# A change to a kernel

A Trainium2 kernel in Tile for eight cores. Each change is traced through the code before it is run; then its result is given, and at the end why.

## The inputs

From the reference program:

~~~python
D_MODEL = 1024
BATCH = 1
SEQ = 512
DEPTH = 1
PLE_DIM = 256
EPS = 1e-6
SSD_HEADDIM = 64
SSD_INNER = D_MODEL
SSD_HEADS = SSD_INNER // SSD_HEADDIM
SSD_GROUPS = 2
SSD_STATE = 128
SSD_CONV = 4
SSD_CHUNK = 128
SSD_CONV_CH = SSD_INNER + 2 * SSD_GROUPS * SSD_STATE
CONF_CH = D_MODEL
CONF_KERNEL = 31
OFF_XBC = SSD_INNER
OFF_DT = OFF_XBC + SSD_CONV_CH
OFF_GLU = OFF_DT + SSD_HEADS
OFF_GATE = OFF_GLU + 2 * CONF_CH
N_IN = OFF_GATE + 2 * D_MODEL
N_GROUPS = 4
EXPERTS_PER_GROUP = 8
N_EXPERTS = N_GROUPS * EXPERTS_PER_GROUP
TOP_K = 2
D_EXPERT = 512
MOE_BLOCK = 256
kernel_name = 'hybrid_ssd_conformer_hmoe_block'
~~~

The reference program's inputs, by name, type and shape, before any split over the cores:

~~~text
x: bfloat16 [1, 512, 1024]
p: bfloat16 [1, 1, 512, 256]
norm_mix_g: bfloat16 [1, 1024]
w_in: bfloat16 [1, 1024, 6672]
ssd_conv_w: bfloat16 [1, 4, 1536]
ssd_conv_b: bfloat16 [1, 1536]
ssd_dt_bias: bfloat16 [1, 16]
ssd_a_log: bfloat16 [1, 16]
ssd_d: bfloat16 [1, 16]
ssd_norm_g: bfloat16 [1, 1024]
w_ssd_out: bfloat16 [1, 1024, 1024]
conf_dw_w: bfloat16 [1, 31, 1024]
conf_dw_b: bfloat16 [1, 1024]
conf_ln_g: bfloat16 [1, 1024]
conf_ln_b: bfloat16 [1, 1024]
w_conf_out: bfloat16 [1, 1024, 1024]
w_o: bfloat16 [1, 1024, 1024]
norm_ffn_g: bfloat16 [1, 1024]
router_group_w: bfloat16 [1, 1024, 4]
router_group_b: bfloat16 [1, 4]
router_expert_w: bfloat16 [1, 1024, 32]
router_expert_b: bfloat16 [1, 32]
expert_w_gate: bfloat16 [1, 32, 1024, 512]
expert_w_up: bfloat16 [1, 32, 1024, 512]
expert_w_down: bfloat16 [1, 32, 512, 1024]
norm_ple_g: bfloat16 [1, 1024]
w_ple_gate: bfloat16 [1, 1024, 1024]
w_ple_proj: bfloat16 [1, 256, 1024]
final_norm_g: bfloat16 [1024]
~~~

## The kernel

This version passes the check below. Parts that the changes do not touch are left out, as marked.

~~~python
from contextlib import ExitStack
import numpy as np
import concourse.bass as bass
from concourse import mybir
from concourse.libnrt import ArmIdentity
from concourse.replica_groups import get_dma_mask_from_physical
BF = mybir.dt.bfloat16
F16 = mybir.dt.float16
F32 = mybir.dt.float32
I32 = mybir.dt.int32
U32 = mybir.dt.uint32
AF = mybir.ActivationFunctionType
OP = mybir.AluOpType
AX = mybir.AxisListType
SH = ("core_a", "core_b", "hbm")
EPS = 1e-6
CAP = 96
SX = 2.0 ** -6
SC = 2.0 ** -4
SY = 2.0 ** -8
NE = 4
PIECES = [(0, 2), (2, 2), (4, 2), (6, 1), (7, 1)]
ORDER = [0, 3, 1, 2]
ARMS = 512
NTH = -(-512 // CAP) - 1
NPE, NDV, NPO = 24, 6, 1
def input_shard_spec():
    return {
        "p": (None, None, SH, None),
        "expert_w_gate": (None, SH, None, None),
        "expert_w_up": (None, SH, None, None),
        "expert_w_down": (None, SH, None, None),
    }
def kernel(tc, ins, outs):
    nc = tc.nc
    V, A, P, T, S = nc.vector, nc.scalar, nc.gpsimd, nc.tensor, nc.sync
    GR = [list(range(8))]
    with ExitStack() as es:
# ... lines 39 to 41 left out
        SZ = {BF: 2, F16: 2, F32: 4, I32: 4, U32: 4}
        def al(name, shape, dt, at=None):
            n = SZ[dt]
            for s in shape[1:]:
                n *= s
            n = (n + 31) // 32 * 32
            if at is None:
                off = cur[0]
                cur[0] += n
            else:
                off = at[0]
                at[0] += n
            return sb.tile(shape, dt, name=name, offset=off)
        def acc(name="acc"):
            return ps.tile([128, 512], F32, name=name, tag="acc", bufs=4)
        def tpt(dt, name="tp"):
            return ps.tile([128, 1024], dt, name=name, tag="tp", bufs=2)
        def smt(name="sm"):
            return ps.tile([128, 512], F32, name=name, tag="sm", bufs=2)
# ... lines 61 to 67 left out
        U = [al(f"U{i}", [128, 4, 512], F16) for i in range(2)]
        UG = al("UG", [128, 4, 32], F16)
# ... lines 70 to 75 left out
        fsrc = [al(f"fsrc{i}", [64, 256], BF) for i in range(4)]
        idb = al("idb", [128, 128], BF)
        idh = al("idh", [128, 128], F16)
        id32 = al("id32", [128, 128], F32)
# ... lines 80 to 90 left out
        vrow = al("vrow", [8, 128], BF)
        vrow2 = al("vrow2", [48, 128], BF)
        vecs = al("vecs", [128, 56], F32)
        crow = al("crow", [32, 128], BF)
        crow2 = al("crow2", [25, 128], BF)
        cvec = al("cvec", [128, 32], F32)
        svec = al("svec", [128, 25], F32)
        gexp = al("gexp", [128, 6, 8, 64], BF)
# ... lines 99 to 120 left out
        NW = ["ga", "gb", "xs", "z"]
# ... lines 122 to 141 left out
        E = al("E", [128, 4, 2, 128], F16)
# ... lines 143 to 169 left out
        ytmp = al("ytmp", [128, 512], F32)
        cvh = al("cvh", [128, 31], F32)
        rbp = al("rbp", [128, 516], F32)
        rbc = rbp[:, 4:516]
# ... lines 174 to 181 left out
        ) as cc:
# ... lines 183 to 189 left out
            def sel(out, src, pat, op, base, cm):
                P.affine_select(out=out[:], in_=src[:], pattern=pat, compare_op=op, fill=0.0, base=base, channel_multiplier=cm)
            sel(idb, onb, [[1, 128]], OP.is_equal, 0, -1)
            sel(id32, on32, [[1, 128]], OP.is_equal, 0, -1)
            sel(tri32, on32, [[1, 128]], OP.is_ge, 0, -1)
# ... lines 195 to 207 left out
            D = S.dma_start
# ... lines 209 to 213 left out
            col = {
                "z": pid * 128, "xs": pid * 128 + 1024,
                "ga": pid * 128 + 2576, "gb": pid * 128 + 3600,
            }
            bulk = []
            def chain(d, depth):
                if len(bulk) >= depth:
                    tc.add_manual_dep(d.ins, bulk[-depth].ins.name, mybir.DependencyInfo(mybir.DependencyClass.Sync, mybir.DependencyReason.DATA), reason="throttle")
                bulk.append(d)
            depth = [4]
            def ld(out, in_):
                chain(S.dma_start(out=out, in_=in_), depth[0])
            def lw(n):
                chain(D(out=win[n][:], in_=w[:, :, bass.ds(col[n], 128)]), 6)
            pidp = P.partition_id()
            Q = P.dma_start
            Q(out=crow[0:31, :], in_=ins["conf_dw_w"][0][:, bass.ds(pidp * 128, 128)])
            Q(out=crow[31:32, :], in_=ins["conf_dw_b"][0:1, bass.ds(pidp * 128, 128)])
            Q(out=dtb[:], in_=ins["ssd_dt_bias"][0:1, bass.ds(pidp * 2, 2)].to_broadcast([128, 2]))
            Q(out=alog[:], in_=ins["ssd_a_log"][0:1, bass.ds(pidp * 2, 2)].to_broadcast([128, 2]))
            Q(out=crow2[0:4, :], in_=ins["ssd_conv_w"][0][:, bass.ds(pidp * 128, 128)])
            Q(out=crow2[20:21, :], in_=ins["ssd_conv_b"][0:1, bass.ds(pidp * 128, 128)])
            Q(out=crow2[21:25, :], in_=ins["ssd_conv_b"][0, 1024:1536].rearrange("(b c) -> b c", c=128))
            lw("xs")
            D(out=wdt[:], in_=w[:, :, bass.ds(pid * 2 + 2560, 2)])
            lw("gb")
            for b in range(4):
                D(out=crow2[4 + b * 4:8 + b * 4, :], in_=ins["ssd_conv_w"][0][:, 1024 + b * 128:1152 + b * 128])
            lw("ga")
            for hh in range(2):
                chain(D(out=wbc[:, hh * 4:hh * 4 + 4, :], in_=w[:, hh * 4:hh * 4 + 4, 2048:2560]), 6)
            lw("z")
            for h in range(2):
# ... lines 247 to 250 left out
            def kv(ap):
                return ap.rearrange("(k p) n -> p k n", p=128)
            for wt, n in [(wco, "w_conf_out"), (wso, "w_ssd_out"), (woo, "w_o")]:
                for hh in range(8):
                    ld(wt[:, hh:hh + 1, :], kv(ins[n][0])[:, hh:hh + 1, :])
            ld(wrb[:, :, 0:4], kv(ins["router_group_w"][0]))
            ld(wrb[:, :, 8:40], kv(ins["router_expert_w"][0]))
            def lexp(e, tl):
                for tt, n, kk in zip(tl, ["expert_w_gate", "expert_w_up", "expert_w_down"], [8, 8, 4]):
                    src = kv(ins[n][0, e])
                    for hh in range(4):
                        sl = slice(hh * kk // 4, (hh + 1) * kk // 4)
                        ld(tt[:, sl, :], src[:, sl, :])
            lexp(0, wexp[0])
            def after(b, a):
                tc.add_manual_dep(b.ins, a.ins.name, mybir.DependencyInfo(mybir.DependencyClass.Sync, mybir.DependencyReason.DATA), reason="order")
            def pw_half(out, in_):
                return P.tensor_tensor(out, in_, half[0:in_.shape[0], 0:in_.shape[1]], OP.pow)
            wsrc_ = [wsrc[:]]
            wu_ = acc("wu")
            def warm(n, dep=None):
                for i in range(n):
                    wi = T.matmul(wu_[:], lhsT=idb[:], rhs=wsrc_[0], start=True, stop=True)
                    if dep is not None:
                        after(wi, dep)
                        dep = None
            warm(4)
            pv = acc("pv")
            pvb = pv[:].bitcast(BF)
            T.transpose(pvb[:, 0:8], vrow[:], idb[0:8, 0:8])
            A.copy(vecs[:, 0:8], pvb[:, 0:8])
            def stat(t):
                if t % 2 == 0:
                    return A.activation(jnk[:], xt[t], AF.Square, scale=1.0 / 32.0, accum_out=ss[:, t:t + 1])
                return V.scalar_tensor_tensor(jnk2[:], xt[t], 1.0 / 1024.0, xt[t], OP.mult, OP.mult, accum_out=ss[:, t:t + 1])
            xp = [ps.tile([128, 1024], BF, name="xp", tag=("tp", "sm")[i // 2], bufs=2) for i in range(4)]
            for t in range(4):
                if t < 2:
                    stat(t)
                for k in range(8):
                    T.transpose(xp[k // 2][:, (k % 2) * 512 + t * 128:(k % 2) * 512 + (t + 1) * 128], xt[t][:, k * 128:(k + 1) * 128], idb[:])
            for k in range(8):
                src = xp[k // 2][:, (k % 2) * 512:(k % 2) * 512 + 512]
                if k % 2:
                    uv = V.tensor_scalar(uT[k], src, vecs[:, k:k + 1], None, OP.mult)
                else:
                    ua = A.activation(uT[k], src, AF.Copy, scale=vecs[:, k:k + 1])
            st2 = stat(2)
            after(st2, ua)
            after(stat(3), uv)
            P.tensor_scalar(ss[:], ss[:], EPS, None, OP.add)
            pwx = pw_half(rst[:], ss[:])
            def pd(out, in_):
                after(P.dma_start(out=out, in_=in_), pwx)
            for i, n in enumerate(["ssd_norm_g", "conf_ln_g", "conf_ln_b"]):
                pd(out=vrow2[i * 8:(i + 1) * 8, :], in_=ins[n][0].rearrange("(c p) -> c p", p=128))
            for i, n in enumerate(["norm_ffn_g", "norm_ple_g"]):
                pd(out=vrow2[24 + i * 8:32 + i * 8, :], in_=ins[n][0].rearrange("(c p) -> c p", p=128))
            pd(out=vrow2[40:48, :], in_=ins["final_norm_g"].rearrange("(c p) -> c p", p=128))
            small = [
                (rbias[:, 0:4], ins["router_group_b"][0:1, :].to_broadcast([64, 4])),
                (rbias[:, 8:40], ins["router_expert_b"][0:1, :].to_broadcast([64, 32])),
            ]
            for o_, i_ in small:
                pd(out=o_, in_=i_)
            V.tensor_copy(rsh[:], rst[:])
            V.tensor_tensor(rsl[:], rst[:], rsh[:], OP.subtract)
            V.memset(onm[:], 1.0 / 1024.0)
            P.tensor_copy(idh[:], id32[:])
            P.tensor_scalar(trs[:], tri32[:], SC, None, OP.mult)
            P.tensor_copy(iotac[:], iotaci[:])
            P.tensor_copy(iota32[:], iota32i[:])
            pc = smt()
            pcb = pc[:].bitcast(BF)
            T.transpose(pcb[:, 0:32], crow[:], idb[0:32, 0:32])
            A.copy(cvec[:], pcb[:, 0:32])
            A.activation(cvh[:], cvec[:, 0:31], AF.Copy, scale=0.5)
            eai = A.activation(ea[:], alog[:], AF.Exp)
            after(eai, st2)
            lastm = [None]
            def proj(names, dep=None):
                o = {n: acc() for n in names}
                for k in range(8):
                    for n in names:
                        mi = T.matmul(o[n][:], lhsT=win[n][:, k, :], rhs=uT[k], start=(k == 0), stop=(k == 7))
                        lastm[0] = mi
                        if dep is not None:
                            after(mi, dep)
                            dep = None
                return o
            dgc0 = []
            for k in range(NPE):
                if k % 5 > 2:
                    di = P.tensor_scalar(dgc[:, k, :], idb[:], cvh[:, k:k + 1], None, OP.mult)
                else:
                    di = A.activation(dgc[:, k, :], idb[:], AF.Copy, scale=cvh[:, k:k + 1])
                dgc0.append(di)
            o1 = proj(["xs"])
            dps = smt()
            for t in range(4):
                for k in range(8):
                    T.matmul(dps[:, t * 2:t * 2 + 2], lhsT=uT[k][:, t * 128:(t + 1) * 128], rhs=wdt[:, k, :], start=(k == 0), stop=(k == 7))
            o2 = proj(["gb"], lastm[0])
            rb = acc("rb")
            for t in range(4):
                for part in (rsh, rsl):
                    T.matmul(rb[:, t * 128:(t + 1) * 128], lhsT=part[:, t:t + 1].to_broadcast([128, 128]), rhs=idb[:], start=(part is rsh), stop=(part is rsl))
            rbi = A.copy(rbc, rb[:])
            V.tensor_tensor(xpad[:, 3:515], o1["xs"][:], rbc, OP.mult)
            V.tensor_tensor(dtp[:], dps[:, 0:8].rearrange("p (c h) -> p c h", h=2), rst[:].unsqueeze(2).to_broadcast([128, 4, 2]), OP.mult)
            V.tensor_tensor(dtp[:], dtp[:], dtb[:].unsqueeze(1).to_broadcast([128, 4, 2]), OP.add)
            A.activation(dtv[:], dtp[:], AF.Softplus)
            V.scalar_tensor_tensor(dta[:], dtv[:], -1.0, ea[:].unsqueeze(1).to_broadcast([128, 4, 2]), OP.mult, OP.mult)
            V.tensor_scalar(dtsc[:], dtv[:], SX, None, OP.mult)
            V.tensor_scalar(dskf[:], dsk[:], SX * SC, None, OP.mult)
            dfl = dta[:].rearrange("p c h -> p (c h)")
            V.tensor_copy(dth[:], dfl)
            V.tensor_tensor(dtl[:], dfl, dth[:], OP.subtract)
            sp = smt()
            T.matmul(sp[:, 0:8], lhsT=trib[:], rhs=dth[:], start=True, stop=False)
            T.matmul(sp[:, 0:8], lhsT=trib[:], rhs=dtl[:], start=False, stop=True)
            V.tensor_copy(acol[:], sp[:, 0:8])
            for cp in range(2):
                sg = ps.tile([128, 512], F32, name="acs", tag="tp", bufs=2)
                for j in range(4):
                    for part in (dth, dtl):
                        T.matmul(sg[:, j * 128:(j + 1) * 128], lhsT=part[:, cp * 4 + j:cp * 4 + j + 1].to_broadcast([128, 128]), rhs=trib[:], start=(part is dth), stop=(part is dtl))
                for j in range(4):
                    sgi = V.tensor_scalar(sgm[:, cp * 4 + j, :], sg[:, j * 128:(j + 1) * 128], acol[:, cp * 4 + j:cp * 4 + j + 1], 0.0, OP.subtract, OP.min)
                sv = sg[:].rearrange("p (c h l) -> p c h l", c=2, h=2)
                A.activation(cdec[:, cp * 2:cp * 2 + 2].unsqueeze(3), sv[:, :, :, 127:128], AF.Exp)
                if cp == 0:
                    A.activation(Ea[:, 0], sv[:, 1], AF.Exp)
                else:
                    A.activation(Ea[:, 1:3], sv, AF.Exp)
                last_exp = A.activation(E[:, cp * 2:cp * 2 + 2, :, :], sgm[:, cp * 4:cp * 4 + 4].rearrange("p (c h) l -> p c h l", h=2), AF.Exp)
            for k, di in enumerate(dgc0):
                after(di, last_exp if k % 5 <= 2 else pwx)
            o2.update(proj(["ga"]))
            V.tensor_tensor(raw[:], o2["gb"][:], rbc, OP.mult)
            thi = A.activation(thg[:], raw[:], AF.Tanh, scale=0.5)
            for k in range(8, NPE):
                if k % 5 <= 2:
                    after(dgc0[k], thi)
            V.tensor_tensor(gar[:], o2["ga"][:], rbc, OP.mult)
            V.scalar_tensor_tensor(gpad[:, 30:542], thg[:], 1.0, gar[:], OP.add, OP.mult)
            pc2 = smt()
            pcb2 = pc2[:].bitcast(BF)
            T.transpose(pcb2[:, 0:25], crow2[:], idb[0:25, 0:25])
            V.tensor_copy(svec[:], pcb2[:, 0:25])
            for k in range(4):
                V.tensor_scalar(dgs[:, k, :], idb[:], svec[:, k:k + 1], None, OP.mult)
            bcp = acc("bcp")
            bcpv = bcp[:, 0:268].rearrange("p (b t) -> p b t", b=4)
            for b in range(4):
                for k in range(8):
                    T.matmul(bcpv[:, b], lhsT=wbc[:, k, b * 128:(b + 1) * 128], rhs=uTp[k][:, bass.ds(pidT * 64 + 1, 67)], start=(k == 0), stop=(k == 7))
            def tap(eng, dst, k, first):
                if first:
                    eng.tensor_scalar(dst[:], gpad[:, k:k + 512], cvh[:, k:k + 1], None, OP.mult)
                else:
                    eng.scalar_tensor_tensor(dst[:], gpad[:, k:k + 512], cvh[:, k:k + 1], dst[:], OP.mult, OP.add)
            for k in range(NPE + NDV, 31):
                tap(P, cvp, k, k == NPE + NDV)
            after(V.tensor_tensor(bcr[:, :, 0:67], bcpv, rbp[:, bass.ds(pidv * 64 + 1, 67)].unsqueeze(1).to_broadcast([128, 4, 67]), OP.mult), sgi)
            for b in range(4):
                V.tensor_scalar(bcv[:, b], bcr[:, b, 0:64], svec[:, 4 + b * 4:5 + b * 4], None, OP.mult)
                for k in range(1, 4):
                    V.scalar_tensor_tensor(bcv[:, b], bcr[:, b, k:k + 64], svec[:, 4 + b * 4 + k:5 + b * 4 + k], bcv[:, b], OP.mult, OP.add)
            cv = acc("cv")
            for k in range(4):
                T.matmul(cv[:], lhsT=dgs[:, k, :], rhs=xpad[:, k:k + 512], start=(k == 0), stop=(k == 3))
            for b in range(4):
                sil = A.activation(sendB[:, b % 2 * 4:b % 2 * 4 + 4, b // 2, :], bcv[:, b].unsqueeze(1).to_broadcast([128, 4, 64]), AF.Silu, bias=svec[:, 21 + b:22 + b])
                after(sil, last_exp)
            inc = cc.remote_dma_broadcast_einops(recvB[:], sendB[:], remote_sem=sB, rearrange="R p S k f -> S p k R f")
            cc.wait_inc(sB, inc, acquire=[recvB[:]])
            after(A.activation(xsT[:], cv[:], AF.Silu, bias=svec[:, 20:21]), last_exp)
            o4 = proj(["z"])
            A.copy(raw[:], o4["z"][:])
            P.tensor_tensor(raw[:], raw[:], rbc, OP.mult)
            after(A.activation(sz[:], raw[:], AF.Silu), last_exp)
            cvc = acc("cvc")
            def conv(lo, hi):
                for k in range(lo, hi):
                    T.matmul(cvc[:], lhsT=dgc[:, k, :], rhs=gpad[:, k:k + 512], start=(k == 0), stop=(k == NPE - 1))
            def gate(i):
                og = proj([("g1", "g2")[i]])
                r = (raw, thg)[i]
                A.copy(r[:], og[("g1", "g2")[i]][:])
                P.tensor_tensor(r[:], r[:], rbc, OP.mult)
                gti = A.activation(sendG[:, :, i, :], r[:].rearrange("p (s t) -> p s t", s=8), AF.Tanh, scale=0.5)
                return gti
            pv2_ = tpt(BF)
            T.transpose(pv2_[:, 0:48], vrow2[:], idb[0:48, 0:48])
            A.copy(vecs[:, 8:56], pv2_[:, 0:48])
            for i, r in enumerate([1, 4, 5, 6, 2, 3]):
                P.tensor_copy(gexp[:, i], vecs[:, r * 8:r * 8 + 8].unsqueeze(2).to_broadcast([128, 8, 64]))
            tpx = tpt(BF)
            for k in range(8):
                T.transpose(tpx[:, k * 64:(k + 1) * 64], xown[:, k * 128:(k + 1) * 128], idb[0:64, 0:64])
            A.copy(xTo[:].rearrange("p c t -> p (c t)"), tpx[:, 0:512])
            tpp = tpt(BF)
            for k in range(2):
                T.transpose(tpp[:, k * 64:(k + 1) * 64], pown[:, k * 128:(k + 1) * 128], idb[0:64, 0:64])
            A.copy(pT[:].rearrange("p c t -> p (c t)"), tpp[:, 0:128])
            conv(0, NPE // 2)
            BT, CT = [recvB[:, i].rearrange("p r f -> p (r f)") for i in range(2)]
            tx = tpt(F16)
            for c in range(4):
                T.transpose(tx[:, c * 128:(c + 1) * 128], xsT[:, c * 128:(c + 1) * 128], idh[:])
            V.tensor_tensor(
                xdt[:].rearrange("p c h q -> p (c h) q"), tx[:, 0:512].rearrange("p (j q) -> p j q", q=64),
                dtsc[:].rearrange("p c h -> p (c h)").unsqueeze(2).to_broadcast([128, 8, 64]), OP.mult)
            V.tensor_tensor(
                xde[:].rearrange("p c h q -> p (c h) q"), xdt[:].rearrange("p c h q -> p (c h) q"),
                E[:, :, :, 127:128].rearrange("p c h o -> p (c h) o").to_broadcast([128, 8, 64]), OP.mult)
            conv(NPE // 2, NPE)
            for k in range(NPE, NPE + NDV):
                tap(V, cvd, k, k == NPE)
            V.tensor_tensor(cvd[:], cvd[:], cvp[:], OP.add)
            V.scalar_tensor_tensor(sendC[:].rearrange("p s t -> p (s t)"), cvc[:], cvec[:, 31:32], cvd[:], OP.add, OP.add)
            inc = cc.remote_dma_broadcast_einops(recvC[:], sendC[:], remote_sem=sC, rearrange="R p S f -> S p R f")
            cc.wait_inc(sC, inc, acquire=[recvC[:]])
            tb = tpt(F16)
            for c in range(3):
                T.transpose(tb[:, c * 128:(c + 1) * 128], BT[:, c * 128:(c + 1) * 128], idh[:])
            A.copy(Bt[:, 0:3, :], tb[:, 0:384].rearrange("p (c n) -> p c n", c=3))
            cb = acc("cb")
            for c in range(4):
                T.matmul(cb[:, c * 128:(c + 1) * 128], lhsT=BT[:, c * 128:(c + 1) * 128], rhs=CT[:, c * 128:(c + 1) * 128], start=True, stop=True)
            V.tensor_tensor(cbm[:], cb[:].rearrange("p (c l) -> p c l", c=4), trs[:].unsqueeze(1).to_broadcast([128, 4, 128]), OP.mult)
            for h in range(2):
                V.tensor_tensor(Mm[:, :, h, :], E[:, :, h, :], cbm[:], OP.mult)
                V.scalar_tensor_tensor(Ct[:, :, h, :], Ea[:, :, h, :], SC, CT[:, 128:512].rearrange("p (c l) -> p c l", c=3), OP.mult, OP.mult)
            gate(0)
            st = smt()
            for c in range(3):
                T.matmul(st[:, c * 128:(c + 1) * 128], lhsT=Bt[:, c, :], rhs=xde[:, c].rearrange("p h q -> p (h q)"), start=True, stop=True)
            V.tensor_copy(stf[:, 0, :], st[:, 0:128])
            for c in range(1, 3):
                for h in range(2):
                    hs = slice(h * 64, h * 64 + 64)
                    V.scalar_tensor_tensor(stf[:, c, hs], stf[:, c - 1, hs], cdec[:, c, h:h + 1], st[:, c * 128 + h * 64:c * 128 + h * 64 + 64], OP.mult, OP.add)
            V.tensor_copy(prevs[:], stf[:])
            yy = [ry[0]]
            F = lambda n, dt=F32, shape=None: al(n, shape or [128, 8, 64], dt, at=yy)
            xc = F("xc"); xg = F("xg"); xc2 = F("xc2", BF); tln = F("tln"); cact = F("cact", F16)
            ysq = F("ysq", BF); yg = F("yg", F16)
            gs1 = F("gs1"); m1 = F("m1"); m2 = F("m2"); mix = F("mix", F16)
            assert yy[0] - ry[0] <= 20480 + 512
            yy = [ry[0]]
            hg = F("hg"); hg16 = F("hg16", F16); hsq = F("hsq", BF)
            yy = [ry[0]]
            xe = F("xe", F16, [128, 8, 3, 128]); Sel = F("Sel", F16, [128, 4, 3, 128]); SelT = F("SelT", F16, [128, 3, 512])
            hgt = F("hgt", F16, [128, 4, CAP]); hdn = F("hdn", BF, [128, 4, CAP])
            hgt2 = F("hgt2", F16, [128, 4, CAP]); hdn2 = F("hdn2", BF, [128, 4, CAP])
            yex = F("yex", F16, [128, 3, 1024])
            e1_at = yy[0]
            yy = [ry[0]]
            h2 = F("h2"); h2g = F("h2g", BF); h2s = F("h2s", BF); pv2 = F("pv2", F32, [64, 1]); pr2 = F("pr2", F32, [64, 1]); pd = F("pd", F32, [64, 64]); pbs = F("pbs", F32, [128, 64])
            lg2 = F("lg2"); tg2 = F("tg2"); h3 = F("h3"); h3g = F("h3g", BF); h3s = F("h3s", BF)
            rt3 = F("rt3", F32, [64, 1]); rr3 = F("rr3", F32, [64, 1])
            assert yy[0] <= e1_at
            yy = [e1_at]
            for e in ORDER[1:3]:
                wexp.update({e: (F(f"wg{e}", BF, [128, 8, 512]), F(f"wu{e}", BF, [128, 8, 512]), F(f"wd{e}", BF, [128, 4, 1024]))})
                lexp(e, wexp[e])
                if e == ORDER[1]:
                    late = len(bulk) - 7
            hT = F("hT")
# ... lines 522 to 546 left out
            def rstd_col(sq, eps, v, r, name, dep=None):
                t = smt(name)
                for k in range(8):
                    ri = T.matmul(t[0:64, 0:1], lhsT=sq[:, k, :], rhs=onm[:, 0:1], start=(k == 0), stop=(k == 7))
                    if dep is not None:
                        after(ri, dep)
                        dep = None
                lnl[:] = [ri]
# ... lines 555 to 559 left out
            def bc_row(r, name, inst=False):
                b = smt(name + "b")
                bi = T.matmul(b[:, 0:64], lhsT=r[:, 0:1].to_broadcast([64, 128]), rhs=id32[0:64, 0:64], start=True, stop=True)
                return (b[:, 0:64], bi) if inst else b[:, 0:64]
            def rstd_row(sq, eps, v, r, name, dep=None):
                rstd_col(sq, eps, v, r, name, dep)
                return bc_row(r, name)
            def bc(ap, n):
                return ap.unsqueeze(1).to_broadcast([128, n, 64])
            lg = gate(1)
            mn = smt("mn")
            for k in range(8):
                mni = T.matmul(mn[:, 0:64], lhsT=onm[:], rhs=recvC[:, k, :], start=(k == 0), stop=(k == 7))
# ... lines 573 to 575 left out
            xgi = V.tensor_tensor(xg[:], xc[:], gexp[:, 4], OP.mult)
            after(lg, xci)
            yp = acc("yp")
            for c in range(4):
                for h in range(2):
                    o = yp[h * 64:(h + 1) * 64, c * 128:(c + 1) * 128]
                    ypi = T.matmul(o, lhsT=xdt[:, c, h, :], rhs=Mm[:, c, h, :], start=True, stop=(c == 0))
                    if c == h == 0:
                        after(ypi, mni)
                    if c:
                        ypi = T.matmul(o, lhsT=prevs[:, c - 1, h * 64:(h + 1) * 64], rhs=Ct[:, c - 1, h, :], start=False, stop=True)
# ... lines 587 to 589 left out
            cc.wait_inc(sY, inc, acquire=[recvY[:]])
            after(xgi, syi)
            rstd_col(xc2, 0, lnv, lnr, "ln")
            after(lg, lnl[1])
            wu_ = acc("wu")
            wsrc_[0] = gpad[:, 30:542]
# ... lines 596 to 604 left out
            V.tensor_tensor(yg[:], recvY[:], gexp[:, 0], OP.mult)
            after(A.activation(ysq[:], recvY[:], AF.Square), cai)
            mmi = []
            def mm64s(wt, rhs, name):
                ts = [acc(name) for hf in range(2)]
                for kh in range(2):
                    for hf in range(2):
                        for d in range(4):
                            for k in range(kh * 4, kh * 4 + 4):
                                T.matmul(ts[hf][:, d * 64:(d + 1) * 64], lhsT=wt[:, k, (hf * 4 + d) * 128:(hf * 4 + d + 1) * 128], rhs=rhs[:, k, :], start=(k == 0 and d == 0), stop=(k == 7 and d == 3))
                return [t[:, 0:256].rearrange("p (c t) -> p c t", c=4) for t in ts]
            def mm64(wt, rhs, name, nk=8, mid=None):
                o = []
                for hf in range(2):
                    t = acc(name)
                    for d in range(4):
                        for k in range(nk):
                            mmi[:] = [T.matmul(t[:, d * 64:(d + 1) * 64], lhsT=wt[:, k, (hf * 4 + d) * 128:(hf * 4 + d + 1) * 128], rhs=rhs[:, k, :], start=(k == 0), stop=(k == nk - 1))]
                            if hf == 1 and d == 1 and k == 0 and mid is not None:
                                after(mmi[0], lnl[0])
                    if hf == 0 and mid is not None:
                        mid()
                    o.append(t[:, 0:256].rearrange("p (c t) -> p c t", c=4))
                return o
            def gate_(i):
                return recvG[:, i * 4:i * 4 + 4].rearrange("p r g f -> p (r g) f")
            yc = mm64(wco, cact, "yc", mid=lambda: after(P.tensor_copy(wr[:], wrb[:]), rstd_col(ysq, 1, yv, yr, "yss", mmi[0])))
            lmm = [mmi[0]]
            after(A.activation(emask[96:128, 0, 3:4], half[96:128, 0:1], AF.Exp, scale=0.0), lnl[1])
            yb, ybi = bc_row(yr, "yss", True)
            after(ybi, lmm[0])
            ys = mm64(wso, yg, "ys")
            for i, q in enumerate(H2):
                V.scalar_tensor_tensor(m2[:, q], gate_(1)[:, q], 1.0, yc[i], OP.add, OP.mult)
            V.scalar_tensor_tensor(gs1[:], gate_(0), 1.0, bc(yb, 8), OP.add, OP.mult)
            for i, q in enumerate(H2):
                m1i = V.tensor_tensor(m1[:, q], ys[i], gs1[:, q], OP.mult)
                if i:
                    after(m1i, mxi)
                mxi = V.tensor_tensor(mix[:, q], m1[:, q], m2[:, q], OP.add)
            ho = mm64s(woo, mix, "ho")
            for i, q in enumerate(H2):
                V.scalar_tensor_tensor(hT[:, q], ho[i], 0.5, xTo[:, q], OP.mult, OP.add)
                V.tensor_tensor(hg[:, q], hT[:, q], gexp[:, 1, q], OP.mult)
                A.activation(hsq[:, q], hT[:, q], AF.Square)
                A.copy(hg16[:, q], hg[:, q])
            rxx = [rx[0]]
            wexp[ORDER[3]] = (al("wgx", [128, 8, 512], BF, at=rxx), al("wux", [128, 8, 512], BF, at=rxx), al("wdx", [128, 4, 1024], BF, at=rxx))
            wpl = al("wpl", [128, 8, 1024], BF, at=rxx)
            wpp = al("wpp", [128, 2, 1024], BF, at=rxx)
            rstd_col(hsq, 0, rt, rr, "tl")
            P.tensor_copy(rbf[:], rbias[:])
            tl2 = smt("tl2")
            for k in range(8):
                T.matmul(tl2[0:64, 0:40], lhsT=hg[:, k, :], rhs=wr[:, k, :], start=(k == 0), stop=(k == 7))
# ... lines 660 to 663 left out
            for i in range(2):
                A.activation(usrc[i][:], tu[0:64, i * 512:(i + 1) * 512], AF.Copy, scale=rr[:, 0:1])
            def send_u(i, sem):
                inc = cc.remote_dma_broadcast_einops(U[i][:], usrc[i][:], remote_sem=sem, repeat="R (a p) f -> S (R p) a f", sizes={"p": 16})
                cc.wait_inc(sem, inc, acquire=[U[i][:]])
# ... lines 669 to 682 left out
            for i in range(2):
                A.activation(gden[:, i:i + 1], vd[:], AF.Tanh, scale=0.5 - i)
            V.tensor_scalar(gden[:, 2:4], gden[:, 0:2], gp[:, 1:2], gp[:, 1:2], OP.mult, OP.add)
            V.tensor_scalar(gA[:], iota32[:], eif[:, 0:1], gden[:, 2:3], OP.is_equal, OP.mult)
# ... lines 687 to 694 left out
            ug4 = UG[:, :, bass.ds(pidv * 4, 4)]
            mski = V.tensor_scalar(msk[:], ug4, 0.0, None, OP.is_gt)
            V.tensor_copy(G4h[:], ug4)
            pp = smt("pp")
            for a in range(4):
                T.matmul(pp[:, a * 4:a * 4 + 4], lhsT=trib[:], rhs=msk[:, a, :], start=True, stop=(a == 0))
                for b in range(a):
                    T.matmul(pp[:, a * 4:a * 4 + 4], lhsT=onb[:], rhs=msk[:, b, :], start=False, stop=(b == a - 1))
            for b in range(4):
                T.matmul(pp[:, 16:20], lhsT=onb[:], rhs=msk[:, b, :], start=(b == 0), stop=(b == 3))
            V.tensor_tensor(posh[:].rearrange("p a e -> p (a e)"), pp[:, 0:16], msk[:].rearrange("p a e -> p (a e)"), OP.mult)
            depth[0] = 5
            lexp(ORDER[3], wexp[ORDER[3]])
            for d in bulk[late:late + 5]:
                after(d, gst)
            after(P.memset(ovf[:], 0.0), mski)
            def moe_round(SelT, yex):
                for a in range(4):
                    sl_ = V.tensor_tensor(Sel[:, a, :, 0:CAP], iotac[:].unsqueeze(1).to_broadcast([128, 3, CAP]), posh[:, a, 0:3].unsqueeze(2).to_broadcast([128, 3, CAP]), OP.is_equal)
                    sl_ = V.tensor_tensor(Sel[:, a, :, CAP:128], iotac[:].rearrange("p (j c) -> p j c", j=3), posh[:, a, 3:4].unsqueeze(2).to_broadcast([128, 3, 32]), OP.is_equal)
                sels.append(sl_)
                for dh in range(2):
                    os_ = [acc("xe") if dh == 0 or d > 1 else ps.tile([128, 512], F32, name="xe", tag="tp", bufs=2) for d in range(4)]
                    for a in range(4):
                        for d in range(4):
                            T.matmul(os_[d][:, 0:384], lhsT=U[dh][:, a, d * 128:(d + 1) * 128], rhs=Sel[:, a].rearrange("p e c -> p (e c)"), start=(a == 0), stop=(a == 3))
                    for d in range(4):
                        f = xe[:, dh * 4 + d].rearrange("p e c -> p (e c)")
                        if d % 2:
                            V.tensor_copy(f, os_[d][:, 0:384])
                        else:
                            A.copy(f, os_[d][:, 0:384])
                wps = smt("wps")
                for j in range(3):
                    for a in range(4):
                        T.matmul(wps[:, j * 4:j * 4 + 4], lhsT=Sel[:, a, j, :], rhs=G4h[:, a, :], start=(a == 0), stop=(a == 3))
                V.tensor_tensor(wcm[:], wps[:, 0:12].rearrange("p (j e) -> p j e", j=3), emask[:], OP.mult)
                V.reduce_sum(wc[:], wcm[:], axis=AX.X)
                for j in range(3):
                    tS = tpt(F16, "tS")
                    for a in range(4):
                        T.transpose(tS[:, a * 128:(a + 1) * 128], Sel[:, a, j, :], idh[:])
                    V.tensor_scalar(SelT[:, j].rearrange("c (r a u) -> c a r u", r=8, a=4), tS[:, 0:512].rearrange("c (a r u) -> c a r u", a=4, r=8), wc[:, j:j + 1], None, OP.mult)
                def gate_up(e):
                    wg, wu, wd = wexp[e]
                    def xs_(k):
                        return xe[:, k, e, 0:CAP] if e < 3 else xe[:, k, :, CAP:128]
                    og, ou = acc("og"), acc("ou")
                    for f in range(4):
                        for k in range(8):
                            T.matmul(og[:, f * CAP:(f + 1) * CAP], lhsT=wg[:, k, f * 128:(f + 1) * 128], rhs=xs_(k), start=(k == 0), stop=(k == 7))
                    for f in range(4):
                        for k in range(8):
                            T.matmul(ou[:, f * CAP:(f + 1) * CAP], lhsT=wu[:, k, f * 128:(f + 1) * 128], rhs=xs_(k), start=(k == 0), stop=(k == 7))
                    sg_, hd_ = (hgt, hdn) if ORDER.index(e) % 2 == 0 else (hgt2, hdn2)
                    A.activation(sg_[:].rearrange("p f c -> p (f c)"), og[:, 0:4 * CAP], AF.Silu)
                    V.tensor_tensor(hd_[:].rearrange("p f c -> p (f c)"), ou[:, 0:4 * CAP], sg_[:].rearrange("p f c -> p (f c)"), OP.mult)
                def down(e):
                    wd = wexp[e][2]
                    hd_ = hdn if ORDER.index(e) % 2 == 0 else hdn2
                    for hh in range(2):
                        oy = acc("oy")
                        for f in range(4):
                            T.matmul(oy[0:CAP, :], lhsT=hd_[:, f, :], rhs=wd[:, f, hh * 512:(hh + 1) * 512], start=(f == 0), stop=(f == 3))
                        hs = slice(hh * 512, (hh + 1) * 512)
                        for j in range(3):
                            if e < 3 and j != e:
                                continue
                            o_, i_ = (yex[0:CAP, j, hs], oy[0:CAP, :]) if e < 3 else (yex[CAP:128, j, hs], oy[j * 32:(j + 1) * 32, :])
                            if (hh + j * (e == 3)) % 2:
                                V.tensor_copy(o_, i_)
                            else:
                                A.copy(o_, i_)
                gate_up(ORDER[0])
                for i in range(1, NE):
                    gate_up(ORDER[i])
                    down(ORDER[i - 1])
                down(ORDER[NE - 1])
            def combine(SelT, yex, d):
                o = acc("cmb")
                for j in range(3):
                    T.matmul(o[:], lhsT=yex[:, j, d * 128:(d + 1) * 128], rhs=SelT[:, j, :], start=(j == 0), stop=(j == 2))
                return o
            sels = []
            moe_round(SelT, yex)
            after(V.reduce_max(cntf[:, 0:1], pp[:, 16:20], axis=AX.X), sels[0])
            V.tensor_tensor(cntf[:, 1:1 + NTH], thr[:], cntf[:, 0:1].to_broadcast([128, NTH]), OP.is_lt)
            V.reduce_sum(cntf[:, 0:1], cntf[:, 1:1 + NTH], axis=AX.X)
            V.tensor_copy(cnti[:, 0:1], cntf[:, 0:1])
            nr = nc.values_load(cnti[0:1, 0:1], min_val=0, max_val=NTH)
            with tc.If(nr > 0):
                with tc.For_i(0, nr, 1) as i:
                    V.tensor_scalar(posh[:], posh[:], -float(CAP), None, OP.add)
                    moe_round(SelT2, yex2)
                    for d in range(8):
                        o = combine(SelT2, yex2, d)
                        V.tensor_tensor(ovf[:, d], o[:], ovf[:, d], OP.add)
            ld(wpp[:], kv(ins["w_ple_proj"][0]))
            for hh in range(8):
                ld(wpl[:, hh:hh + 1, :], kv(ins["w_ple_gate"][0])[:, hh:hh + 1, :])
            for d in range(8):
                o = combine(SelT, yex, d)
                p, (d0, n) = [(i, pc) for i, pc in enumerate(PIECES) if pc[0] <= d < sum(pc)][0]
                V.tensor_tensor(msend[p][:, :, d - d0, :], o[:].rearrange("q (r f) -> q r f", r=8), ovf[:, d].rearrange("q (r f) -> q r f", r=8), OP.add)
                if d == d0 + n - 1:
                    inc = cc.remote_dma_broadcast_einops(recvM[p][:], msend[p][:], remote_sem=sM[p], rearrange="R p S c f -> S p R c f")
                    cc.wait_inc(sM[p], inc, acquire=[recvM[p][:]])
            pps = acc("pps")
            for d in range(8):
                for k in range(2):
                    T.matmul(pps[:, d * 64:(d + 1) * 64], lhsT=wpp[:, k, d * 128:(d + 1) * 128], rhs=pT[:, k, :], start=(k == 0), stop=(k == 1))
            A.activation(pw[:], pps[:], AF.Copy, scale=0.5)
            wu_ = acc("wu")
            wsrc_[0] = wpl[:, 0, 0:512]
            warm(4)
        fat = [re0]
        fin = [al(f"fin{i}", [128, 4, 256], BF, at=fat) for i in range(4)]
        frr = al("frr", [128, 4, 1], F32, at=fat)
        ids = [ArmIdentity(k, n=ARMS) for k in range(ARMS)]
        with tc.collective(replica_groups=GR, shared_outs=[f[:] for f in fin] + [frr[:]], sems=5) as cc:
            mo = []
            for hf in range(2):
                mt = acc("mo")
                mo.append(mt[:, 0:256].rearrange("p (c t) -> p c t", c=4))
                for p, (d0, n) in enumerate(PIECES):
                    if d0 // 4 != hf:
                        continue
                    for r in range(8):
                        lmo = T.matmul(mt[:, d0 % 4 * 64:(d0 % 4 + n) * 64], lhsT=idh[:], rhs=recvM[p][:, r].rearrange("p c f -> p (c f)"), start=(r == 0), stop=(r == 7))
            for q in H2:
                V.tensor_tensor(h2[:, q], mo[q.start // 4], hT[:, q], OP.add)
                V.tensor_tensor(h2g[:, q], h2[:, q], gexp[:, 2, q], OP.mult)
                A.activation(h2s[:, q], h2[:, q], AF.Square)
            rstd_col(h2s, 0, pv2, pr2, "sp2", lmo)
            pga = [acc("pg") for hf in range(2)]
            for kh in range(2):
                for hf in range(2):
                    for d in range(4):
                        for k in range(kh * 4, kh * 4 + 4):
                            pgi = T.matmul(pga[hf][:, d * 64:(d + 1) * 64], lhsT=wpl[:, k, (hf * 4 + d) * 128:(hf * 4 + d + 1) * 128], rhs=h2g[:, k, :], start=(k == 0 and d == 0), stop=(k == 7 and d == 3))
                            after(pgi, lmo)
                    if kh == 1 and hf == 0:
                        pb, pbi = bc_row(pr2, "sp2", True)
                        after(pbi, pgi)
                        lmo = pbi
            warm(9, pbi)
# ... lines 841 to 843 left out
            for i, q in enumerate(H2):
                V.tensor_tensor(lg2[:, q], pg[i], bc(pbs[:], 4), OP.mult)
                A.activation(tg2[:, q], lg2[:, q], AF.Tanh, scale=0.5)
                V.scalar_tensor_tensor(tg2[:, q], tg2[:, q], 1.0, pwv[:, q], OP.add, OP.mult)
                V.tensor_tensor(h3[:, q], tg2[:, q], h2[:, q], OP.add)
                A.activation(h3s[:, q], h3[:, q], AF.Square)
                V.tensor_tensor(h3g[:, q], h3[:, q], gexp[:, 3, q], OP.mult)
            def gather(dst, src, sem):
                inc = cc.remote_dma_broadcast_einops(dst[:], src[:], remote_sem=sem, repeat="R (p a) f -> S (R p) a f", sizes={"p": 16})
                cc.wait_inc(sem, inc, acquire=[dst[:]])
            tf = [tpt(BF, "tf") for i in range(2)]
            for i in range(4):
                ft = tf[i // 2][0:64, i % 2 * 256:(i % 2 + 1) * 256]
                for k in range(2):
                    T.transpose(ft[:, k * 128:(k + 1) * 128], h3g[:, i * 2 + k, :], idb[:])
                if i % 2:
                    A.copy(fsrc[i][:], ft)
                else:
                    V.tensor_copy(fsrc[i][:], ft)
# ... lines 863 to 866 left out
            for i in range(4):
                for a in range(4):
                    if a == 3:
                        A.activation(fin[i][:, a, :], fin[i][:, a, :], AF.Copy, scale=frr[:, a, :])
                    else:
                        V.tensor_scalar(fin[i][:, a, :], fin[i][:, a, :], frr[:, a, :], None, OP.mult)
                S.dma_start(out=outs[0][0].rearrange("(q a) f -> q a f", a=4)[:, :, i * 256:(i + 1) * 256], in_=fin[i][:])
~~~

## The check

Each version is built for the chip and then run in the instruction-level simulator with its race detector on. The run must end, and the outputs must be finite and agree with the reference within bounds. A version can fail by a data race, a semaphore race, a deadlock, NaN or inf, wrong values, a read of memory that it has not written, or a refusal by the build. The simulator fills memory that was never written with NaN and refuses most reads of bytes that still belong to an earlier tile. Tile gives a tile its slot at its first write; tiles of one tag take their slots in the order in which the code first writes them, while other ready work may be reordered; a deadlock over slots is found when the kernel is built.

## Change 1, to the kernel above

~~~diff
--- before.py
+++ after.py
@@ -320,11 +320,6 @@
             P.tensor_scalar(trs[:], tri32[:], SC, None, OP.mult)
             P.tensor_copy(iotac[:], iotaci[:])
             P.tensor_copy(iota32[:], iota32i[:])
-            pc = smt()
-            pcb = pc[:].bitcast(BF)
-            T.transpose(pcb[:, 0:32], crow[:], idb[0:32, 0:32])
-            A.copy(cvec[:], pcb[:, 0:32])
-            A.activation(cvh[:], cvec[:, 0:31], AF.Copy, scale=0.5)
             eai = A.activation(ea[:], alog[:], AF.Exp)
             after(eai, st2)
             lastm = [None]
@@ -338,6 +333,13 @@
                             after(mi, dep)
                             dep = None
                 return o
+            o1 = proj(["xs"])
+            pc = smt()
+            pcb = pc[:].bitcast(BF)
+            cti = T.transpose(pcb[:, 0:32], crow[:], idb[0:32, 0:32])
+            after(cti, lastm[0])
+            A.copy(cvec[:], pcb[:, 0:32])
+            A.activation(cvh[:], cvec[:, 0:31], AF.Copy, scale=0.5)
             dgc0 = []
             for k in range(NPE):
                 if k % 5 > 2:
@@ -345,7 +347,6 @@
                 else:
                     di = A.activation(dgc[:, k, :], idb[:], AF.Copy, scale=cvh[:, k:k + 1])
                 dgc0.append(di)
-            o1 = proj(["xs"])
             dps = smt()
             for t in range(4):
                 for k in range(8):
@@ -427,6 +428,7 @@
             cc.wait_inc(sB, inc, acquire=[recvB[:]])
             after(A.activation(xsT[:], cv[:], AF.Silu, bias=svec[:, 20:21]), last_exp)
             o4 = proj(["z"])
+            zlast = lastm[0]
             A.copy(raw[:], o4["z"][:])
             P.tensor_tensor(raw[:], raw[:], rbc, OP.mult)
             after(A.activation(sz[:], raw[:], AF.Silu), last_exp)
@@ -442,7 +444,8 @@
                 gti = A.activation(sendG[:, :, i, :], r[:].rearrange("p (s t) -> p s t", s=8), AF.Tanh, scale=0.5)
                 return gti
             pv2_ = tpt(BF)
-            T.transpose(pv2_[:, 0:48], vrow2[:], idb[0:48, 0:48])
+            pvi = T.transpose(pv2_[:, 0:48], vrow2[:], idb[0:48, 0:48])
+            after(pvi, zlast)
             A.copy(vecs[:, 8:56], pv2_[:, 0:48])
             for i, r in enumerate([1, 4, 5, 6, 2, 3]):
                 P.tensor_copy(gexp[:, i], vecs[:, r * 8:r * 8 + 8].unsqueeze(2).to_broadcast([128, 8, 64]))
@@ -761,7 +764,10 @@
                             if e < 3 and j != e:
                                 continue
                             o_, i_ = (yex[0:CAP, j, hs], oy[0:CAP, :]) if e < 3 else (yex[CAP:128, j, hs], oy[j * 32:(j + 1) * 32, :])
-                            if (hh + j * (e == 3)) % 2:
+                            if hh and e == ORDER[NE - 1]:
+                                V.tensor_copy(o_[:, 0:256], i_[:, 0:256])
+                                A.copy(o_[:, 256:512], i_[:, 256:512])
+                            elif (hh + j * (e == 3)) % 2:
                                 V.tensor_copy(o_, i_)
                             else:
                                 A.copy(o_, i_)
~~~

### Trace

1. The hunks, in order.
   - Hunk 1 removes the block `pc = smt()`, `T.transpose(pcb[:, 0:32], ...)`, the copy to `cvec` and the scaling into `cvh`.
   - Hunk 2 puts `o1 = proj(["xs"])` (tag acc) first, then that block (tag sm), with `after(cti, lastm[0])`.
   - Hunk 3 removes the old `o1` line after the `dgc0` loop.
   - Hunk 4 names `zlast` after `o4 = proj(["z"])`.
   - Hunk 5 adds `after(pvi, zlast)` to the transpose into `pv2_` (tag tp).
   - Hunk 6 splits one copy from `oy` to `yex` into columns 0:256 on VectorE and 256:512 on ScalarE, when `hh` is 1 and `e == ORDER[NE - 1]`.

2. Are names bound before use? `proj` is defined before the new `o1` line, and `lastm = [None]` stands above it. Inside `proj`, k=0 to 7 each set `lastm[0] = mi`, so at `after(cti, lastm[0])` it is the xs matmul with k=7, an instruction and not None. `cvec` and `cvh` are written just before the `dgc0` loop, whose first read is `cvh[:, 0:1]`. The removed lines fed nothing printed between the two positions: `eai` reads only `alog`. `o1["xs"]` is still read later by the `xpad` product. Closed.

3. Can the new edge make a cycle over sm slots? The first writes on sm run xp[2], xp[3], `pc`, `dps`, `sp`, as before. `pc` takes the slot of an xp tile once its `uT` readers (k=4 to 7) finish. The xs matmuls read all eight `uT[k]`, so those readers come before `lastm[0]` in any case. `dps` takes the second xp slot, and `sp` needs a release; `pc` is released by `A.copy(cvec[:], pcb[:, 0:32])`, which needs only `cti`.

   The xs matmuls need `win["xs"]`, `uT` and an acc slot; acc order is wu, pv, xs, so the third of four slots is free. None of these reads `cvec`, `cvh` or an sm tile still to come. The chain is uT, xs, cti, cvec, cvh, dgc, with no way back.

4. Does the chain close further on, through `after(di, last_exp ...)`? `last_exp` depends on `sgm`, `sg`, `dth`, `dtv`, `dps` and `rst`. `dps` follows `pc` in its tag, and `pc` needs xs. For k=0, 1, 2 the ScalarE `dgc` waits for `last_exp`; for k=8, 10 and on it also waits for `thi`, which comes from `o2["gb"]` and `rbc`. None of those reads `dgc`; the first reader is `conv`. The Pool ones (k % 5 > 2: k=3, 4, 8, 9 and on) wait for `pwx` and `cvh`. `proj(["gb"], lastm[0])` still sees the xs tail, since neither `cti` nor the `dps` matmuls alter `lastm`. No cycle.

5. Is the data of `cti` right? `crow` rows 0 to 31 are filled by the two Pool DMAs; the output is [128, 32] bf16 in its own bank. The Trainium skill's PSUM page warns that a transpose clears the bank's bits and writes pairs of 2-byte slots; 32 is even and unit-step, and no accumulation shares the bank. Closed.

6. Is `zlast` safe? It is captured before `gate` changes `lastm`, so it is z with k=7. z needs `win["z"]`, `uT` and an acc slot. z is the ninth acc tile (wu, pv, xs, gb, rb, ga, bcp, cv, z), so it waits on releases of early tiles, whose readers use `rbc`, `svec` and `cvh`. `pv2_` feeds `vecs[:, 8:56]` and then `gexp`, none of which z or those readers uses; `uT` uses only `vecs[:, 0:8]`.

   On tp the order remains both `sg` tiles, `pv2_`, `tpx`, `tpp`, `tx`; nothing z needs stands later on tp. The delay is only time.

7. Which trip does hunk 6 hit? ORDER[3] is 2, so e=2 and only j=2 survives the `continue`. `o_` is `yex[0:96, 2, 512:1024]` and `i_` is `oy[0:96, :]`, both [96, 512]. The slices 0:256 and 256:512 cover every column once. For e=2, hh=0 the test falls through to `A.copy`; for e=3 to the old parity. Both engines may read PSUM and write SBUF.

8. Do the two reads of one `oy` bank collide? The Trainium skill's PSUM page says VectorE and ScalarE reads in one bank and quadrant collide even at disjoint columns, here quadrants 0 to 2. But both reads are of one tile, and Tile serializes any same-bank pair of two engines within a tensor. It is not inside `tile_critical`. So the halves run one after the other; little time is saved, nothing breaks. The `yex` halves are disjoint, and `combine` reads both under Tile's tracking; the same holds for `yex2` in the loop.

9. Weighing: the new edges all point forward, tag order is kept, and every moved read has its writer before it. The riskiest access is the pair of reads of `oy` by two engines; the same-tensor bank dependence closes it. The forecast is a pass.

Verdict before the run: it passes the check (chance of passing: 93 in 100).

### Result

The version passed the check.

## Why change 1 passed

A near version read memory that it had not written, or went out of bounds:

~~~text
concourse.bass_interp.WorkerFailure: Worker process crashed during simulation: 1 (exit code 1), 2 (exit code 1), 3 (exit code 1), 4 (exit code 1), 5 (exit code 1), 6 (exit code 1), 7 (exit code 1), 8 (exit code 1)
Worker 1 raised RuntimeError: Attempt to read data for sbuf tensor cvh_223 (id: 129) accessed memory that's uninitialized
(The other workers' errors are in this exception's `raised`, and on stderr.)
~~~

From that version to this one:

~~~diff
--- before.py
+++ after.py
@@ -334,4 +334,11 @@
                             dep = None
                 return o
+            o1 = proj(["xs"])
+            pc = smt()
+            pcb = pc[:].bitcast(BF)
+            cti = T.transpose(pcb[:, 0:32], crow[:], idb[0:32, 0:32])
+            after(cti, lastm[0])
+            A.copy(cvec[:], pcb[:, 0:32])
+            A.activation(cvh[:], cvec[:, 0:31], AF.Copy, scale=0.5)
             dgc0 = []
             for k in range(NPE):
@@ -341,5 +348,4 @@
                     di = A.activation(dgc[:, k, :], idb[:], AF.Copy, scale=cvh[:, k:k + 1])
                 dgc0.append(di)
-            o1 = proj(["xs"])
             dps = smt()
             for t in range(4):
@@ -347,10 +353,4 @@
                     T.matmul(dps[:, t * 2:t * 2 + 2], lhsT=uT[k][:, t * 128:(t + 1) * 128], rhs=wdt[:, k, :], start=(k == 0), stop=(k == 7))
             o2 = proj(["gb"], lastm[0])
-            pc = smt()
-            pcb = pc[:].bitcast(BF)
-            cti = T.transpose(pcb[:, 0:32], crow[:], idb[0:32, 0:32])
-            after(cti, lastm[0])
-            A.copy(cvec[:], pcb[:, 0:32])
-            A.activation(cvh[:], cvec[:, 0:31], AF.Copy, scale=0.5)
             rb = acc("rb")
             for t in range(4):
~~~

The easiest place to break was the move of the block that fills `cvh`. Its first readers are the `dgc0` builds, `P.tensor_scalar(dgc[:, k, :], idb[:], cvh[:, k:k + 1], ...)` and the ScalarE form beside it. Tile records a dependency on a writer that the code has already traced, so `A.activation(cvh[:], cvec[:, 0:31], AF.Copy, scale=0.5)` must stand above the `dgc0` loop. Here it does, after `o1 = proj(["xs"])`.

The near version had the same block, with the same `after(cti, lastm[0])`, below `o2 = proj(["gb"], lastm[0])`. The loop was then traced with no earlier writer of `cvh`, and the run stopped at `cvh_223`, "accessed memory that's uninitialized"; the reader was most likely one of the `dgc0` builds. Moving the block up is what cured it. `o1` had to rise too, so that `lastm[0]` is a matmul when `after` reads it.

The new edge points forward: the xs matmuls read `win["xs"]` and `uT`, and nothing in that chain reads `cvec` or `cvh`. On tag sm `pc` is still first written before `dps`. The two half reads of one `oy` tile are ordered by Tile's same-bank serialization.

On a chip. No chip run of this version is shown, and a pass in the simulator leaves that open.

The trace in hindsight. The forecast was right. Step 2 decided it: `cvec` and `cvh` are written just before the `dgc0` loop, which is the very order that the near version broke. Step 3 closed the edge that came with the move, and step 8 the bank shared by two engines.

The acc count in step 6 is right: "z is the ninth acc tile (wu, pv, xs, gb, rb, ga, bcp, cv, z)". The code calls `wu_ = acc("wu")`, `pv = acc("pv")`, then xs, gb, rb, ga, bcp, cv, z, which is nine, so the count holds. Step 7 holds: ORDER[3] is 2. Step 4 is false at one index: it counts k=8 among the ScalarE builds that wait for `thi`, but 8 % 5 is 3, so k=8 is a Pool build, as the same step says further on, and the first build that waits for `thi` is k=10. Step 6 is false in one name: no printed reader of the acc tiles before z uses `cvh`. Neither slip changes the forecast.

The pass settles the doubts of steps 3, 4 and 6 about a cycle.

To carry over. When a block that fills a tile is moved in Tile code, check that its writes still stand above the first traced read of that tile, and that an `after` on a variable such as `lastm[0]` comes after the call that sets it.
